# A change to a kernel

A Trainium2 kernel in raw Bass. Each change is traced through the code before it is run; then its result is given, and at the end why.

## The inputs

From the reference program:

~~~python
D_MODEL = 1024
BATCH = 1
SEQ = 1024
DEPTH = 1
N_MEM = 256
EPS = 1e-5
NEG_INF = -1e30
H_A = 8
HD_A = 64
D_A = H_A * HD_A
WIN_DIL = ((128, 1), (512, 4), (2048, 16))
BLK = 128
D_B = D_MODEL - D_A
S5_CH = 16
S5_G = D_B // S5_CH
S5_P = 64
D_IN = 3 * D_A + D_B
NUM_BUCKETS = 32
REL_MAX_DIST = 2048
H_X = 4
HD_X = 128
D_X = H_X * HD_X
N_EXPERTS = 32
TOP_K = 4
D_FF = D_MODEL
SWIGLU_ALPHA = 1.702
SWIGLU_LIMIT = 7.0
MOE_BLOCK = 128
kernel_name = "hybrid_dilated_s5_moe_trunk"
_drawn_inputs = setup_inputs
def setup_inputs(seed: int = 0) -> dict:
    key = jax.random.key(seed)
    ks = iter(jax.random.split(key, 40))
    def nrm(shape, scale):
        return scale * jax.random.normal(next(ks), shape, jnp.float32)
    def gain(shape):
        return 1.0 + nrm(shape, 0.01)
    L = DEPTH
    n_idx = jnp.arange(S5_P, dtype=jnp.float32)
    return {
        "x": nrm((BATCH, SEQ, D_MODEL), 1.0),
        "mem": nrm((BATCH, N_MEM, D_MODEL), 1.0),
        "rel_bias": nrm((NUM_BUCKETS, H_A), 0.2),
        "norm_mix": gain((L, D_MODEL)),
        "w_in": nrm((L, D_MODEL, D_IN), D_MODEL ** -0.5),
        "s5_a_re": -0.5 + nrm((L, S5_G, S5_P), 0.01),
        "s5_a_im": math.pi * n_idx + nrm((L, S5_G, S5_P), 0.01),
        "s5_b_re": nrm((L, S5_G, S5_P, S5_CH), (2 * S5_CH) ** -0.5),
        "s5_b_im": nrm((L, S5_G, S5_P, S5_CH), (2 * S5_CH) ** -0.5),
        "s5_c_re": nrm((L, S5_G, S5_CH, S5_P), (2 * S5_P) ** -0.5),
        "s5_c_im": nrm((L, S5_G, S5_CH, S5_P), (2 * S5_P) ** -0.5),
        "s5_log_dt": jax.random.uniform(next(ks), (L, S5_G), jnp.float32,
                                        math.log(1e-3), math.log(1e-1)),
        "s5_d": nrm((L, D_B), 1.0),
        "w_glu": nrm((L, D_B, D_B), D_B ** -0.5),
        "b_glu": nrm((L, D_B), 0.01),
        "g_out_attn": gain((L, D_A)),
        "g_out_ssm": gain((L, D_B)),
        "w_out": nrm((L, D_MODEL, D_MODEL), D_MODEL ** -0.5),
        "norm_xattn": gain((L, D_MODEL)),
        "norm_mem": gain((L, D_MODEL)),
        "w_xq": nrm((L, D_MODEL, D_X), D_MODEL ** -0.5),
        "w_xkv": nrm((L, D_MODEL, 2 * D_X), D_MODEL ** -0.5),
        "w_xo": nrm((L, D_X, D_MODEL), D_X ** -0.5),
        "norm_moe": gain((L, D_MODEL)),
        "w_router": nrm((L, D_MODEL, N_EXPERTS), D_MODEL ** -0.5),
        "b_router": nrm((L, N_EXPERTS), 0.01),
        "w1": nrm((L, N_EXPERTS, D_MODEL, 2 * D_FF), D_MODEL ** -0.5),
        "b1": nrm((L, N_EXPERTS, 2 * D_FF), 0.01),
        "w2": nrm((L, N_EXPERTS, D_FF, D_MODEL), D_FF ** -0.5),
        "b2": nrm((L, N_EXPERTS, D_MODEL), 0.01),
        "norm_final": gain((D_MODEL,)),
    }
def setup_inputs(seed=0):
    import zlib
    import numpy as np
    out = dict(_drawn_inputs(seed))
    spreads = {}
    factors = {'s5_a_re': 64.0,
     'b_glu': 5.786,
     'g_out_attn': 3.736,
     'g_out_ssm': 3.739,
     'norm_xattn': 8.0,
     'norm_mem': 8.0,
     'b1': 64.0,
     'b2': 64.0,
     'norm_final': 30.762,
     'norm_moe': 8.0,
     'b_router': 8.0}
    for name, (base, spread) in spreads.items():
        noise = np.random.default_rng([zlib.crc32(name.encode()), seed]).standard_normal(out[name].shape)
        drawn = base * np.exp(spread * noise) if base else spread * noise
        out[name] = __import__('jax').numpy.asarray(drawn.astype(out[name].dtype))
    for name, factor in factors.items():
        out[name] = (out[name] * factor).astype(out[name].dtype)
    return out
~~~

## The kernel

This version passes the check below. Parts that the changes do not touch are left out, as marked.

~~~python
import math
from collections import namedtuple
from contextlib import ExitStack
import numpy as np
import concourse.bass as bass
from concourse import mybir
F32 = mybir.dt.float32
I32 = mybir.dt.int32
U32 = mybir.dt.uint32
ACT = mybir.ActivationFunctionType
ALU = mybir.AluOpType
AX = mybir.AxisListType
P = 128
# ... lines 14 to 16 left out
NB = S // P
# ... lines 18 to 24 left out
D_B = D - D_A
MB = D_B // P
# ... lines 27 to 39 left out
SLOT_WIDTH = tuple(RANK_WIDTH[r] for r in RANK)
# ... lines 41 to 65 left out
        self.eng, self.sem, self.n = eng, sem, 0
# ... lines 67 to 70 left out
    def link(self, ins):
        self.eng.wait_ge(self.sem, self.step(ins))
def memory(nc, ctx):
    m = {}
    def at(name, kib, shape, dt=F32):
# ... lines 76 to 78 left out
    at("uT", 0, [P, MB, S])
# ... lines 80 to 85 left out
    at("sqa", 16, [P, D_A // P, S])
# ... lines 87 to 106 left out
    small("g_ob", [P, MB])
    small("bglu", [P, MB])
    small("dskip", [P, G])
    small("ss", [P, 32])
    small("rs", [P, 32])
    small("ones", [P, P])
# ... lines 113 to 154 left out
    at("wglu", 130, [P, MB, 512])
# ... lines 156 to 158 left out
    at("yT", 162, [P, MB, T, J])
    at("gate_s", 178, [P, MB, S])
    at("ybT", 80, [P, MB, S])
    at("sq", 16, [P, MB, S])
# ... lines 163 to 239 left out
def root(nc, m, ch, col, width, n=1):
    cols = slice(col, col + n)
    ch.link(nc.gpsimd.tensor_scalar(m.ss[:, cols], m.ss[:, cols], width * EPS, None, ALU.add))
    ch.link(nc.gpsimd.tensor_tensor(m.rs[:, cols], m.ss[:, cols], m.half[:, 0:1].to_broadcast([P, n]), ALU.pow))
    return nc.gpsimd.tensor_scalar(m.rs[:, cols], m.rs[:, cols], math.sqrt(width), None, ALU.mult)
def phase_abc(nc, block, m, a, sem):
    x_in = [sem(f"x_in{b}") for b in range(NB)]
    mem_in, par_in, c_in, b_in, gain_in, mix_in, bn_in, oh_in = (
        sem(n) for n in ("mem_in", "par_in", "c_in", "b_in", "gain_in", "mix_in", "bn_in", "oh_in"))
    wa_in = [sem(f"wa_in{i}") for i in range(6)]
    line_out, skewed, u_out, U_in, zero_ok, pad_out, k_out, m1_in = (
        sem(n) for n in ("line_out", "skewed", "u_out", "U_in", "zero_ok", "pad_out", "k_out", "m1_in"))
# ... lines 252 to 256 left out
        sem(n) for n in ("lam_ok", "lam_act", "lam_inv", "s5_step", "prep_ok", "tables_ok", "bt_ok", "cp_step"))
    scan_step, ones_row = sem("scan_step"), sem("ones_row")
    scored, maxed, exped, den_step, divided, probs_t, near_ok, far_t, far_ok, valued, squares, normed = (
        sem(n) for n in ("scored", "maxed", "exped", "den_step", "divided", "probs_t", "near_ok", "far_t", "far_ok", "valued", "squares", "normed"))
# ... lines 261 to 265 left out
    banks, at = [], {}
    def plan(name, who):
        at[name] = len(banks)
        banks.append(who)
    for half in range(2):
        for k in range(KC):
            plan(("x", half, k), "act" if k % 2 == 0 else "dve")
        plan(("rsb", half), "dve")
        if half == 0:
            for n in range(3):
                plan(("line", n), "dve")
    plan("prm", "act")
    plan(("c", 0), "act")
    plan(("c", 1), "act")
    plan("b1", "act")
    plan("b2", "act")
    for k in range(KC):
        plan(("mem", k), "act" if k % 2 == 0 else "dve")
    plan(("bm", 0), "act")
    plan(("bm", 1), "act")
    for q in range(8):
        plan(("v", 0, q), "act")
        plan(("v", 1, q), "dve")
        if q + 2 < 8:
            plan(("bm", q + 2), "act")
    for q in range(8):
        plan(("k", q), "act")
    for q in range(8):
        plan(("y", q), "dve")
# ... lines 295 to 303 left out
    tiles = [(hp, b) for hp in range(H_A // 2) for b in range(NB)]
# ... lines 305 to 396 left out
    def _(act):
        act.dma_start(m.ohb[:], a.onehot).then_inc(oh_in, 16)
        act.dma_start(m.rb[0:NUM_BUCKETS], a.rel_bias).then_inc(oh_in, 16)
        def square(b, row):
            if b:
                act.wait_ge(squared, b)
            nc.scalar.activation(m.junk[:], row, ACT.Square, accum_out=m.ss[:, b:b + 1]).then_inc(squared, 1)
# ... lines 404 to 407 left out
        def plain(name, dst, src):
            g = at[name]
            act.wait_ge(t_full, g + 1)
            return nc.scalar.activation(dst, src(t_bank(g)), ACT.Copy).then_inc(t_act, 1)
# ... lines 412 to 439 left out
        for b in range(2):
            i = VM0 + b
            act.wait_ge(p_full, i + 1)
            nc.scalar.activation(m.vm[:, b, :], p_bank(i), ACT.Copy).then_inc(p_act, 1)
        def bm_out(q):
# ... lines 445 to 447 left out
            nc.scalar.activation(m.Bm[:, q % 2, :, 0:P], src, ACT.Copy)
            nc.scalar.activation(m.Bm[:, q % 2, :, P:P + ST], src[:, :, 0:ST], ACT.Copy).then_inc(t_act, 1)
# ... lines 450 to 457 left out
        for b in range(NB):
# ... lines 459 to 462 left out
            nc.scalar.activation(m.v[:, b, :], p_bank(i), ACT.Identity, scale=m.rs[:, b:b + 1]).then_inc(p_act, 1)
        def exps(t):
            hp, b = tiles[t]
            lo = first(b)
            for e in range(2):
# ... lines 468 to 474 left out
                col = 2 * (t % 4) + e
                nc.scalar.activation(m.pr[:, t % 2, e, lo:BIAS], m.sc[:, t % 2, e, lo:BIAS], ACT.Exp, bias=m.neg[:, col:col + 1], scale=-1.0,
                                     accum_out=m.den[:, col:col + 1]).then_inc(exped, 1)
        def near(t):
# ... lines 479 to 485 left out
            nc.scalar.activation(dst, src, ACT.Copy).then_inc(near_ok, 1)
        def squares_of(hp):
            act.wait_ge(valued, 9 * hp + 9)
            for half in range(2):
                nc.scalar.activation(m.sqa[:, hp, 512 * half:512 * half + 512], m.ps[:, 6 + half, :], ACT.Square).then_inc(squares, 1)
# ... lines 491 to 499 left out
    def _(dve):
# ... lines 501 to 513 left out
        def diagonals(half):
            if half:
                dve.wait_ge(t_full, at[("rsb", 0)] + 1)
            for n in range(4):
                b = 4 * half + n
                dve.wait_ge(rooted, b + 1)
                nc.vector.tensor_scalar(m.diag[:, n, :], m.ident[:], m.rs[:, b:b + 1], None, ALU.mult).then_inc(diag_ok, 1)
# ... lines 521 to 534 left out
        def cp_of(t):
# ... lines 536 to 540 left out
            cp.link(nc.vector.tensor_tensor(m.Cp[:, :, t * CH:(t + 1) * CH], s0, s1, ALU.add))
# ... lines 542 to 562 left out
        for b in range(N_MEM // P):
            dve.wait_ge(rooted, NB + b + 1)
            nc.vector.tensor_scalar(m.memrow[:, b], m.memrow[:, b], m.rs[:, NB + b:NB + b + 1], None, ALU.mult).then_inc(scaled, 1)
# ... lines 566 to 598 left out
        for q in range(8):
            g = at[("y", q)]
            dve.wait_ge(t_full, g + 1)
            for n in range(4):
                w = 4 * q + n
                last = nc.vector.scalar_tensor_tensor(out=m.U[:, w, :], in0=m.U[:, w, :], scalar=m.dskip[:, w:w + 1],
                                                      in1=t_bank(g)[:, n * P:(n + 1) * P], op0=ALU.mult, op1=ALU.add)
# ... lines 606 to 611 left out
        ch = Chain(dve, den_step)
        def maxima(t):
            hp, b = tiles[t]
            lo = first(b)
            if b == 0:
                dve.wait_ge(bias_in[hp], 16 * 24)
# ... lines 618 to 620 left out
            for e in range(2):
                col = 2 * (t % 4) + e
                nc.vector.tensor_tensor_reduce(out=m.sc[:, t % 2, e, lo:BIAS], in0=m.ps[:, 2 * (t % 2) + e, lo:BIAS], in1=m.bias[hp][:, e, lo:BIAS],
                                               scale=-1.0, scalar=3.0e38, op0=ALU.add, op1=ALU.min, accum_out=m.neg[:, col:col + 1]).then_inc(maxed, 1)
        def divide(t):
# ... lines 626 to 629 left out
            for e in range(2):
                col = 2 * (t % 4) + e
                pr = m.pr[:, t % 2, e, lo:BIAS]
                nc.vector.tensor_scalar(pr, pr, m.den[:, col:col + 1], None, ALU.mult).then_inc(divided, 1)
        def far(t):
            hp, b = tiles[t]
# ... lines 636 to 639 left out
            if b == 2 and hp >= 2:
                dve.wait_ge(valued, 9 * (hp - 1))
# ... lines 642 to 644 left out
            dst = m.prF[hp % 2]
            last = nc.vector.tensor_copy(dst[0:rows, :, :, b - 2, :], src[0:rows, 0])
            if b >= 6:
                rows = 32 * (b - 5)
                last = nc.vector.tensor_copy(m.prG[hp % 2][0:rows, :, :, b - 6, :], src[0:rows, 1])
            last.then_inc(far_ok, 1)
        def out_of(hp):
            dve.wait_ge(valued, 9 * hp + 9)
            dve.wait_ge(squares, 2 * hp + 2)
            for half in range(2):
                nc.vector.tensor_scalar(m.yaT[:, hp, 512 * half:512 * half + 512], m.ps[:, 6 + half, :], m.g_oa[:, hp:hp + 1], None, ALU.mult).then_inc(normed, 1)
# ... lines 656 to 667 left out
    def _(pe):
        group, product = [0], [0]
        def put(emit):
            g = group[0]
# ... lines 672 to 674 left out
            group[0] += 1
# ... lines 676 to 697 left out
        def rsb_(half):
            pe.wait_ge(diag_ok, 4 * half + 4)
            put(lambda out: nc.tensor.matmul(out, m.ones[:], m.diag[:].rearrange("p n t -> p (n t)"), start=True, stop=True))
# ... lines 701 to 778 left out
        def scores(t):
            hp, b = tiles[t]
            if t >= 2:
                pe.wait_ge(maxed, 2 * (t - 1))
            for e in range(2):
                rows, out = slice(ST * e, ST * e + ST), m.ps[:, 2 * (t % 2) + e, :]
                keys = slice((b - 1) * P if b else 0, (b + 1) * P)
                last = nc.tensor.matmul(out[:, BIAS - (2 * P if b else P):BIAS], m.qT[rows, hp, b * P:(b + 1) * P], m.kT[rows, hp, keys], start=True, stop=True)
            if b >= 2:
                for g in range(4):
                    for e in range(2):
                        rows, out = slice(ST * e, ST * e + ST), m.ps[32 * g:32 * g + 32, 2 * (t % 2) + e, first(b):BIAS - 2 * P]
                        keys = m.kT[rows, hp, 0:(b - 1) * P].rearrange("p (b g i) -> p b g i", g=4, i=32)[:, :, g]
                        last = nc.tensor.matmul(out.rearrange("p (b i) -> p b i", i=32), m.qT[rows, hp, b * P + 32 * g:b * P + 32 * g + 32], keys, start=True, stop=True)
# ... lines 793 to 811 left out
        def values(t):
            hp, b = tiles[t]
            pe.wait_ge(near_ok, t + 1)
            if b == 0 and hp:
                pe.wait_ge(normed, 2 * hp)
            for s in range(2) if b else (1,):
                for e in range(2):
                    h, out = 2 * hp + e, m.ps[ST * e:ST * e + ST, 6 + b // 4, (b % 4) * P:(b % 4 + 1) * P]
# ... lines 820 to 822 left out
        def far_values(hp):
            pe.wait_ge(far_zero, 5)
            pe.wait_ge(far_ok, 6 * hp + 6)
            pe.wait_ge(vfar_in, 16 * 24)
            for g in range(4):
                for c, lo, hi in ((0, 2, 4), (0, 4, 8), (1, 6, 8)):
                    for e in range(2):
                        h, probs = 2 * hp + e, (m.prF if c == 0 else m.prG)[hp % 2]
# ... lines 831 to 850 left out
    def _(pool):
# ... lines 852 to 855 left out
        nc.gpsimd.memset(m.ones[:], 1.0).then_inc(ident_ok, 1)
        ch = Chain(pool, s5_step)
# ... lines 858 to 862 left out
        tt, ts = nc.gpsimd.tensor_tensor, nc.gpsimd.tensor_scalar
# ... lines 864 to 867 left out
        pool.sem_inc(lam_ok, 1)
# ... lines 869 to 873 left out
        ch.link(ts(lam[:, 10, :], lam[:, 10, :], MAGIC, None, ALU.add))
        ch.link(ts(lam[:, 10, :], lam[:, 10, :], MAGIC, None, ALU.subtract))
        src = lam[:, 4, :]
        for c in (c1, c2, c3):
            ch.link(ts(lam[:, 11, :], lam[:, 10, :], c, None, ALU.mult))
            ch.link(tt(lam[:, 6, :], src, lam[:, 11, :], ALU.subtract))
# ... lines 880 to 883 left out
        ch.link(ts(lam[:, 7, :], lam[:, 6, :], math.pi / 2, None, ALU.add))
        ch.link(tt(lam[:, 7, :], lam[:, 7, :], lam[:, 11, :], ALU.add))
        ch.link(ts(lam[:, 7, :], lam[:, 7, :], top, -top, ALU.min, ALU.max))
        pool.sem_inc(lam_ok, 1)
        pool.wait_ge(lam_act, 4)
        ch.link(tt(lam[:, 14, :], lam[:, 5, :], lam[:, 9, :], ALU.mult))
        ch.link(tt(lam[:, 15, :], lam[:, 5, :], lam[:, 8, :], ALU.mult))
        ch.link(ts(lam[:, 3, :], lam[:, 14, :], -1.0, None, ALU.add))
        ch.link(tt(lam[:, 6, :], lam[:, 0, :], lam[:, 0, :], ALU.mult))
        ch.link(tt(lam[:, 7, :], lam[:, 1, :], lam[:, 1, :], ALU.mult))
        ch.link(tt(lam[:, 6, :], lam[:, 6, :], lam[:, 7, :], ALU.add))
        pool.sem_inc(lam_ok, 1)
        ch.link(tt(lam[:, 7, :], lam[:, 3, :], lam[:, 0, :], ALU.mult))
        ch.link(tt(lam[:, 8, :], lam[:, 15, :], lam[:, 1, :], ALU.mult))
        ch.link(tt(lam[:, 7, :], lam[:, 7, :], lam[:, 8, :], ALU.add))
        pool.wait_ge(lam_inv, 1)
        ch.link(tt(lam[:, 12, :], lam[:, 7, :], lam[:, 6, :], ALU.mult))
        ch.link(tt(lam[:, 7, :], lam[:, 15, :], lam[:, 0, :], ALU.mult))
        ch.link(tt(lam[:, 8, :], lam[:, 3, :], lam[:, 1, :], ALU.mult))
        ch.link(tt(lam[:, 7, :], lam[:, 7, :], lam[:, 8, :], ALU.subtract))
        ch.link(tt(lam[:, 5, :], lam[:, 7, :], lam[:, 6, :], ALU.mult))
# ... lines 905 to 908 left out
        pool.sem_inc(prep_ok, 1)
# ... lines 910 to 919 left out
        for n in range(1, T):
            re, im = Pw[:, n, 0, :], Pw[:, n, 1, :]
            ch.link(tt(t0, re, ar, ALU.mult))
            ch.link(tt(t1, im, ai, ALU.mult))
            ch.link(tt(Pw[:, n + 1, 0, :], t0, t1, ALU.subtract))
            ch.link(tt(t0, re, ai, ALU.mult))
            ch.link(tt(t1, im, ar, ALU.mult))
            ch.link(tt(Pw[:, n + 1, 1, :], t0, t1, ALU.add))
# ... lines 928 to 937 left out
            ch.link(ts(dst, Pw[half, T, 1, :], sign, None, ALU.mult))
        pool.sem_inc(tables_ok, 1)
        wide = [P, G, CH]
        def over(v):
            return v.unsqueeze(2).to_broadcast(wide)
        s0, s1 = (m.tmp[:, i, :].rearrange("p (g c) -> p g c", c=CH) for i in range(2))
        pool.wait_ge(b_in, 64)
        Br, Bi = m.Bri[:, 0], m.Bri[:, 1]
        ch.link(tt(s0, Br, over(zr), ALU.mult))
        ch.link(tt(s1, Bi, over(zi), ALU.mult))
        ch.link(tt(m.bb[:, 0], s0, s1, ALU.subtract))
        ch.link(tt(s0, Br, over(zi), ALU.mult))
        ch.link(tt(s1, Bi, over(zr), ALU.mult))
        ch.link(tt(m.bb[:, 1], s0, s1, ALU.add))
        pool.wait_ge(t_full, at[("x", 1, KC - 1)] + 1)
        for s in range(T):
            ch.link(tt(s0, m.bb[:, 0], over(G12[:, 0, T - 1 - s, :]), ALU.mult))
            ch.link(tt(s1, m.bb[:, 1], over(G12[:, 1, T - 1 - s, :]), ALU.mult))
            ch.link(tt(m.BT[:, :, s * CH:(s + 1) * CH], s0, s1, ALU.add))
        pool.sem_inc(bt_ok, 1)
        pool.wait_ge(cp_step, 27)
        ch.link(nc.gpsimd.memset(m.V[:, 0], 0.0))
        t0, t1 = m.scan_t[:, 0], m.scan_t[:, 1]
        a8 = m.a8[:].rearrange("p (k r) g -> p k r g", k=2)
        t_copied(pool, at[("v", 0, 7)])
        t_copied(pool, at[("v", 1, 7)])
        for j in range(J):
            now, nxt = m.V[:, j], m.V[:, j + 1]
            if j:
                pool.wait_ge(scan_step, 4 * j)
            tt(m.scan_t[:], now.unsqueeze(1).to_broadcast([P, 2, 2, G]), a8, ALU.mult).then_inc(scan_step, 1)
            pool.wait_ge(scan_step, 4 * j + 1)
            tt(nxt, nxt, t0, ALU.add).then_inc(scan_step, 1)
# ... lines 971 to 982 stand in the diff
    def plan(name, count, by):
        at[name] = len(groups)
        groups.extend(by if isinstance(by, list) else [by] * count)
    both = ["act", "dve"]
    plan("Y", 8, "dve")
# ... lines 988 to 995 stand in the diff
        plan(("S", blk), 2, "act")
    for blk in range(9):
        if blk < 8:
            plan(("T", blk), 2, both)
        if blk + 2 < 8:
            plan(("S", blk + 2), 2, "act")
# ... lines 1002 to 1007 stand in the diff
        eng.wait_ge(d_dve if groups[i] == "dve" else d_act, groups[:i + 1].count(groups[i]))
    def scaled_copy(who, i, dst, src, g):
        if who == "act":
            nc.scalar.activation(dst, src, ACT.Identity, scale=g).then_inc(d_act, 1)
        else:
            nc.vector.tensor_scalar(dst, src, g, None, ALU.mult).then_inc(d_dve, 1)
    def spread_copy(who, eng, name, i):
        n = at[name] + i
        if groups[n] != who:
            return
        eng.wait_ge(filled, n + 1)
        half, k = divmod(i, 8)
        if name == "HT":
            scaled_copy(who, n, m.hT[:, k, half * 512:(half + 1) * 512], bank(n), m.g_x[:, k:k + 1])
        else:
            c, half = divmod(i, 2)
            scaled_copy(who, n, m.qxT[:, c, half * 512:(half + 1) * 512], bank(n), 1.0)
    blocks = [(hd, half) for hd in range(H_X) for half in range(2)]
    scale_x = HD_X ** -0.5
    @block.sync
    def _(sp):
        for n in range(2):
            sp.dma_start(m.wo_a[:, n], chunked(a.w_out[0:D_A], slice(512 * n, 512 * n + 512))).then_inc(wout_in[n], 16)
        for g in range(4):
            sp.dma_start(m.h[32 * g:32 * g + 32], a.x.rearrange("(b i g) d -> g i b d", g=4, i=32)[g]).then_inc(h_in, 16)
        for n in range(2):
            sp.dma_start(m.wo_b[:, n], chunked(a.w_out[D_A:D], slice(512 * n, 512 * n + 512))).then_inc(wout2_in, 16)
        sp.dma_start(m.wglu[:], a.w_glu.rearrange("(k p) n -> p k n", p=P)).then_inc(wglu_in, 16)
        sp.wait_ge(gelued, 8)
        for t in range(T):
            sp.dma_start(a.y_dram[:, :, t, :].rearrange("g c j -> c g j"), m.U[t * CH:(t + 1) * CH]).then_inc(yg_out, 16)
        sp.wait_ge(yg_out, 16 * T)
        sp.dma_start(m.yT[:], a.y_dram.rearrange("(m g) c t j -> (g c) m t j", m=MB)).then_inc(y_in, 16)
        sp.wait_ge(filled, at["GL"])
        sp.dma_start(m.wxq[:], chunked(a.w_xq, slice(0, 512))).then_inc(wxq_in, 16)
        sp.wait_ge(gated, 8)
        sp.dma_start(m.wxo[:], a.w_xo.rearrange("(k p) n -> p k n", p=P)).then_inc(wxo_in, 16)
    @block.tensor
    def _(pe):
        count = [0]
        def group(emit):
            i = count[0]
            if i >= 8:
                copied(pe, i - 8)
            emit(bank(i)).then_inc(filled, 1)
            count[0] += 1
        def product(weights, moving, width, kc):
            def emit(out):
                for k in range(kc):
                    last = nc.tensor.matmul(out[:, 0:width], weights(k), moving(k), start=(k == 0), stop=(k == kc - 1))
                return last
            group(emit)
        def transposes(sources):
            def emit(out):
                for n, src in enumerate(sources):
                    last = nc.tensor.transpose(out[:, n * P:(n + 1) * P], src, m.ident[:])
                return last
            group(emit)
        def emit_y(q):
            def emit(out):
                for n in range(4):
                    last = nc.tensor.matmul(out[:, n * P:(n + 1) * P], m.Cp[:, 4 * q + n, CH:CH + P], m.V[:, 0:J, 0, 4 * q + n],
                                            start=True, stop=True)
                return last
# ... lines 1072 to 1079 stand in the diff
        group(lambda out: sums(out, m.sqa))
        for n in range(2):
            pe.wait_ge(wout_in[n], 16)
        for b in range(NB):
            for n in range(2):
                product(lambda k: m.yaT[:, k, b * P:(b + 1) * P], lambda k: m.wo_a[:, n, k, :], 512, 4)
        pe.wait_ge(wglu_in, 16)
        pe.wait_ge(y_in, 16)
        yflat = m.yT[:].rearrange("p m t j -> p m (t j)")
# ... lines 1089 to 1099 stand in the diff
            pe.wait_ge(xn_ready, 4 * (half + 1))
            for k in range(KC):
                transposes([(m.xn, m.xnb)[half][:, n, k * P:(k + 1) * P] for n in range(4)])
        copied(pe, at["HT"] + 14)
        copied(pe, at["HT"] + 15)
        pe.wait_ge(wxq_in, 16)
        for c in range(H_X):
            for half in range(2):
                product(lambda k: m.wxq[:, k, c * P:(c + 1) * P], lambda k: m.hT[:, k, half * 512:(half + 1) * 512], 512, KC)
        copied(pe, at["XQ"] + 6)
        copied(pe, at["XQ"] + 7)
        def emit_scores(blk):
            hd, half = blocks[blk]
            for pair in range(2):
                def emit(out):
                    for n in range(2):
                        q = 4 * half + 2 * pair + n
                        last = nc.tensor.matmul(out[:, n * N_MEM:(n + 1) * N_MEM], m.qxT[:, hd, q * P:(q + 1) * P], m.kmT[:, hd, :],
                                                start=True, stop=True)
                    return last
                group(emit)
        emit_scores(0)
        emit_scores(1)
        for blk in range(9):
            if blk < 8:
                pe.wait_ge(px_ready, blk + 1)
                for c in range(2):
                    transposes([m.px[:, 4 * (blk % 2) + n, c * P:(c + 1) * P] for n in range(4)])
            if blk + 2 < 8:
                emit_scores(blk + 2)
            if blk:
                hd, half = blocks[blk - 1]
                for c in range(2):
                    copied(pe, at[("T", blk - 1)] + c)
                product(lambda k: m.vm[:, k, hd * P:(hd + 1) * P], lambda k: m.pxT[:, (blk - 1) % 2, k, :], 512, 2)
        copied(pe, at[("O", 7)])
        pe.wait_ge(wxo_in, 16)
        for b in range(NB):
            for n in range(2):
                product(lambda k: m.oT[:, k, b * P:(b + 1) * P], lambda k: m.wxo[:, k, n * 512:(n + 1) * 512], 512, H_X)
    @block.vector
    def _(dve):
        ch = Chain(dve, step_dve)
        for q in range(8):
            n = at["Y"] + q
            dve.wait_ge(filled, n + 1)
            yg = m.U[:, 4 * q:4 * q + 4, :]
            nc.vector.tensor_tensor(yg, bank(n).rearrange("p (g j) -> p g j", g=4), yg, ALU.add).then_inc(d_dve, 1)
        dve.wait_ge(filled, at["SA"] + 1)
# ... lines 1149 to 1159 stand in the diff
        for i in range(16):
            add_to_h("PA", i, 10)
        dve.wait_ge(y_in, 16)
        for i in range(8):
            c, half = divmod(i, 2)
            copied(dve, at["GL"] + i)
            dst = m.ybT[:, c, :].rearrange("p (b g jj i) -> p i g b jj", b=NB, g=4, jj=16, i=2)[:, half]
            nc.vector.tensor_tensor(dst, m.yT[:, c, 4 * half:4 * half + 4, :].rearrange("p g (b jj) -> p g b jj", b=NB),
                                    m.gate_s[:, c, half * 512:(half + 1) * 512].rearrange("p (g b jj) -> p g b jj", g=4, b=NB),
                                    ALU.mult).then_inc(gated, 1)
        for c in range(MB):
            dve.wait_ge(sq_b, c + 1)
            nc.vector.tensor_scalar(m.ybT[:, c, :], m.ybT[:, c, :], m.g_ob[:, c:c + 1], None, ALU.mult).then_inc(scaled_b, 1)
        dve.wait_ge(filled, at["SS"] + 1)
        nc.vector.tensor_copy(m.ss[:, 18:26], bank(at["SS"])[:, 0:NB]).then_inc(d_dve, 1)
        dve.wait_ge(rooted_d, 2)
        copied(dve, at["PA"] + 15)
        def norm(b):
            dve.wait_ge(rooted_d, 3 + b)
            dst = (m.xn, m.xnb)[b // 4][:, b % 4, :]
            nc.vector.tensor_scalar(dst, m.h[:, b], m.rs[:, b:b + 1], None, ALU.mult).then_inc(xn_ready, 1)
        for b in range(NB):
            for n in range(2):
                add_to_h("PB", 2 * b + n, 18)
            if b >= 2:
                norm(b - 2)
        norm(NB - 2)
        norm(NB - 1)
        for i in range(16):
            spread_copy("dve", dve, "HT", i)
        for i in range(8):
            spread_copy("dve", dve, "XQ", i)
        def softmax_front(blk):
            cols = slice(4 * (blk % 2), 4 * (blk % 2) + 4)
            for pair in range(2):
                g = at[("S", blk)] + pair
                dve.wait_ge(filled, g + 1)
                ch.step(nc.vector.reduce_max(m.negx[:, cols][:, 2 * pair:2 * pair + 2], bank(g).rearrange("p (n k) -> p n k", n=2), AX.X))
            dve.wait_ge(ch.sem, ch.n)
            nc.vector.tensor_scalar(m.negx[:, cols], m.negx[:, cols], -scale_x, None, ALU.mult).then_inc(maxed_x, 1)
        def softmax_back(blk):
            cols = slice(4 * (blk % 2), 4 * (blk % 2) + 4)
            dve.wait_ge(exped_x, 4 * blk + 4)
            ch.link(nc.vector.reciprocal(m.denx[:, cols], m.denx[:, cols]))
            px = m.px[:, cols, :]
            nc.vector.tensor_tensor(px, px, m.denx[:, cols].unsqueeze(2).to_broadcast([P, 4, N_MEM]), ALU.mult).then_inc(px_ready, 1)
        softmax_front(0)
        softmax_front(1)
        softmax_back(0)
        for blk in range(9):
            if blk < 8:
                g = at[("T", blk)] + 1
                dve.wait_ge(filled, g + 1)
                if blk >= 2:
                    dve.wait_ge(filled, at[("O", blk - 2)] + 1)
                nc.vector.tensor_copy(m.pxT[:, blk % 2, 1, :], bank(g)).then_inc(d_dve, 1)
            if blk + 1 < 8:
                softmax_back(blk + 1)
            if blk + 2 < 8:
                softmax_front(blk + 2)
            if blk:
                hd, half = blocks[blk - 1]
# ... lines 1222 to 1228 stand in the diff
            if b >= 4:
                dve.wait_ge(rooted_d, 2 + NB + b - 4 + 1)
                nc.vector.tensor_scalar(m.xn[:, b - 4, :], m.h[:, b - 4], m.rs[:, b - 4:b - 3], None, ALU.mult)
    @block.scalar
    def _(act):
        ch = Chain(act, step_act)
        for q in range(8):
            copied(act, at["Y"] + q)
            yg = m.U[:, 4 * q:4 * q + 4, :]
            nc.scalar.activation(yg, yg, ACT.Gelu).then_inc(gelued, 1)
        for i in range(8):
            c, half = divmod(i, 2)
            act.wait_ge(filled, at["GL"] + i + 1)
            nc.scalar.activation(m.gate_s[:, c, half * 512:(half + 1) * 512], bank(at["GL"] + i), ACT.Sigmoid,
                                 bias=m.bglu[:, c:c + 1]).then_inc(d_act, 1)
        for c in range(MB):
# ... lines 1245 to 1251 stand in the diff
            spread_copy("act", act, "HT", i)
        for i in range(8):
            spread_copy("act", act, "XQ", i)
        def exps(blk):
            act.wait_ge(maxed_x, blk + 1)
            if blk >= 2:
                act.wait_ge(filled, at[("T", blk - 2)] + 2)
            for n in range(4):
                i = 4 * blk + n
                src = bank(at[("S", blk)] + n // 2)[:, (n % 2) * N_MEM:(n % 2 + 1) * N_MEM]
                ch.link(nc.scalar.activation(m.px[:, i % 8, :], src, ACT.Exp, scale=scale_x,
                                             bias=m.negx[:, i % 8:i % 8 + 1], accum_out=m.denx[:, i % 8:i % 8 + 1]))
                act.sem_inc(exped_x, 1)
                if n % 2:
                    act.sem_inc(d_act, 1)
        exps(0)
        exps(1)
        for blk in range(8):
            g = at[("T", blk)]
            act.wait_ge(filled, g + 1)
            if blk >= 2:
                act.wait_ge(filled, at[("O", blk - 2)] + 1)
            nc.scalar.activation(m.pxT[:, blk % 2, 0, :], bank(g), ACT.Copy).then_inc(d_act, 1)
            if blk + 2 < 8:
                exps(blk + 2)
        for b in range(NB):
            copied(act, at["XO"] + 2 * b + 1)
            ch.link(nc.scalar.activation(m.junkd[:], m.h[:, b], ACT.Square, accum_out=m.ss[:, b:b + 1]))
            act.sem_inc(sq_h, 1)
    @block.gpsimd
    def _(pool):
# ... lines 1283 to 1288 stand in the diff
            pool.wait_ge(sq_h, b + 1)
            root(nc, m, ch, b, D).then_inc(rooted_d, 1)
        pool.wait_ge(xn_ready, NB)
        for b in range(NB):
            pool.wait_ge(sq_h, NB + b + 1)
            root(nc, m, ch, b, D).then_inc(rooted_d, 1)
def phase_e(nc, block, m, a, sem):
    wr_in, acc_out, xn_out = sem("wr_in"), sem("acc_out"), sem("xn_out")
    xn3, step_dve = sem("xn3"), sem("step_dve_e")
    filled, e_act, e_dve = sem("filled_e"), sem("e_act"), sem("e_dve")
    consts, diffed, exped, mask_ok, onehots, sorted_ok = (sem(n) for n in ("consts", "diffed", "exped_e", "mask_ok", "onehots", "sorted_ok"))
    HT, LG, LT, RK, LS = 0, 16, 18, 19, 21
    PAIRS = NB * TOPK
    def copied(eng, i):
        if i < HT + 16:
            eng.wait_ge(e_act if i % 2 == 0 else e_dve, i // 2 + 1)
        else:
            eng.wait_ge(e_dve, 8 + i - LG + 1)
    def bank(i):
        return m.ps[:, i % 8, :]
    @block.sync
    def _(sp):
        sp.dma_start(a.acc_dram[0:S].rearrange("(b p) d -> p b d", p=P), m.h[:]).then_inc(acc_out, 16)
        sp.dma_start(a.acc_dram[S:S + WIN].rearrange("(b p) d -> p b d", p=P), m.h[:, 0:WIN // P]).then_inc(acc_out, 16)
        for half in range(2):
            if half:
                sp.wait_ge(xn3, 4)
            sp.dma_start(a.xn_dram[512 * half:512 * half + 512].rearrange("(b p) d -> p b d", p=P), (m.xn, m.xnb)[half][:]).then_inc(xn_out, 16)
        sp.wait_ge(acc_out, 32)
        sp.wait_ge(xn_out, 32)
        sp.wait_ge(xn3, 4)
        sp.wait_ge(filled, 18)
        sp.wait_ge(sorted_ok, 1)
# ... lines 1322 to 1326 left out
    def _(act):
        act.dma_start(m.wr[:], a.w_router.rearrange("(k p) n -> p k n", p=P)).then_inc(wr_in, 16)
        act.dma_start(m.br[:], a.b_router.rearrange("(n a) -> n a", a=1)).then_inc(wr_in, 16)
        for i in range(0, 16, 2):
            half, k = divmod(i, 8)
            act.wait_ge(filled, i + 1)
# ... lines 1333 to 1336 left out
    def _(pe):
        for half in range(2):
            if half:
                pe.wait_ge(xn3, 4)
            for k in range(KC):
                i = 8 * half + k
                if i >= 8:
                    copied(pe, i - 8)
                for n in range(4):
                    last = nc.tensor.transpose(bank(i)[:, n * P:(n + 1) * P], (m.xn, m.xnb)[half][:, n, k * P:(k + 1) * P], m.ident[:])
                last.then_inc(filled, 1)
# ... lines 1348 to 1350 left out
        for half in range(2):
# ... lines 1352 to 1354 left out
            last.then_inc(filled, 1)
        for b in range(NB):
            if b % 4 == 0:
                copied(pe, LG + b // 4)
            last = nc.tensor.transpose(bank(LT)[:, b * E:(b + 1) * E], m.logitT[:, b * P:(b + 1) * P], m.ident[0:E, 0:E])
        last.then_inc(filled, 1)
# ... lines 1361 to 1363 left out
        nc.tensor.matmul(bank(RK)[:, 0:NB * E], m.tri[:], mask, start=True, stop=True).then_inc(filled, 1)
        nc.tensor.matmul(bank(RK + 1)[:, 0:NB * E], m.ones[:], mask, start=True, stop=True).then_inc(filled, 1)
        for n in range(PAIRS):
            pe.wait_ge(onehots, 3 * (n + 1))
            nc.tensor.matmul(bank(LS), m.lo[:, n % 4, :], m.hi[:, n % 4].rearrange("p a w -> p (a w)"),
                             start=(n == 0), stop=(n == PAIRS - 1)).then_inc(filled, 1)
    @block.vector
    def _(dve):
        ch = Chain(dve, step_dve)
        v = nc.vector
        for b in range(4, NB):
            v.tensor_scalar(m.xnb[:, b - 4, :], m.h[:, b], m.rs[:, b:b + 1], None, ALU.mult).then_inc(xn3, 1)
        for i in range(1, 16, 2):
            half, k = divmod(i, 8)
            dve.wait_ge(filled, i + 1)
            v.tensor_scalar(m.hT[:, k, half * 512:(half + 1) * 512], bank(i), m.g_moe[:, k:k + 1], None, ALU.mult).then_inc(e_dve, 1)
        dve.wait_ge(wr_in, 32)
        for half in range(2):
            dve.wait_ge(filled, LG + half + 1)
            v.tensor_scalar(m.logitT[:, half * 512:(half + 1) * 512], bank(LG + half)[0:E, :], m.br[:], None, ALU.add).then_inc(e_dve, 1)
        dve.wait_ge(filled, LT + 1)
# ... lines 1385 to 1408 left out
        dve.wait_ge(filled, RK + 2)
        ch.link(v.memset(m.pref[:, 0, :], 0.0))
        for b in range(NB):
            ch.link(v.tensor_tensor(m.pref[:, b + 1, :], m.pref[:, b, :], bank(RK + 1)[:, b * E:(b + 1) * E], ALU.add))
        ch.link(v.tensor_tensor(m.rank[:].rearrange("p b e -> p (b e)"), bank(RK)[:, 0:NB * E],
                                m.pref[:, 0:NB, :].rearrange("p b e -> p (b e)"), ALU.add))
        key = (m.key[:, 0], m.key[:, 1])
        ch.link(v.scalar_tensor_tensor(out=key[0], in0=m.pref[0:1, NB, :], scalar=float(E), in1=m.rev[:], op0=ALU.mult, op1=ALU.add))
# ... lines 1417 to 1434 left out
        ch.link(v.scalar_tensor_tensor(out=hif.rearrange("p (b k) -> p b k", k=TOPK), in0=m.idxf[:, :, 0:TOPK], scalar=float(S // P),
                                       in1=rk.rearrange("p (b k) -> p b k", k=TOPK), op0=ALU.mult, op1=ALU.add))
        dve.wait_ge(xn_out, 32)
        for n in range(PAIRS):
            if n >= 4:
                dve.wait_ge(filled, RK + 2 + n - 3)
# ... lines 1441 to 1444 left out
        dve.wait_ge(filled, LS + PAIRS)
# ... lines 1446 to 1449 left out
        ch.link(v.scalar_tensor_tensor(out=m.list_t[:, 1], in0=empty, scalar=4096.0, in1=tok, op0=ALU.mult, op1=ALU.add))
        ch.link(v.tensor_scalar(m.idx_g[:], m.list_t[:, 1], -1.0, None, ALU.add))
        ch.link(v.tensor_tensor(empty, empty, m.dumpid[:], ALU.mult))
        ch.link(v.tensor_tensor(empty, empty, tok, ALU.add))
        ch.link(v.tensor_scalar(m.idx_s[:], empty, -1.0, None, ALU.add))
    @block.gpsimd
    def _(pool):
# ... lines 1457 to 1464 left out
        for width in sorted(set(RANK_WIDTH)):
            run = slice(RANK_WIDTH.index(width), RANK_WIDTH.index(width) + RANK_WIDTH.count(width))
# ... lines 1467 to 1499 left out
def phase_f(nc, block, m, a, sem):
# ... lines 1501 to 1510 left out
        sem(n) for n in ("l2_full", "l2_dve", "o_ready", "idx_ok", "col_ok", "init_f", "need_ok"))
    more = {n: sem("more_" + n) for n in ("idx", "in", "xt", "xc", "w", "row", "l1", "glu", "sig", "act", "at", "ac", "l2", "o", "out", "free", "seen")}
    groups, at = [], {}
    def plan(name, who):
        at[name] = len(groups)
        groups.append(who)
    def plan_x(s):
        for half in range(tiles_of[s]):
            plan(("X", s, half, 0), "dve")
            plan(("X", s, half, 1), "act")
    plan_x(0)
    for s in range(E):
        if s and wide[s - 1]:
            for i in range(4):
                plan(("O", s - 1, i), "out")
        if not wide[s]:
            plan(("A", s, 0), "act")
            plan(("A", s, 1), "act")
# ... lines 1529 to 1605 left out
    def _(pool):
# ... lines 1607 to 1635 left out
        def scatter(s):
            for half in range(tiles_of[s]):
# ... lines 1638 to 1644 left out
                pool.indirect_dma_start(a.acc_dram, bass.IndirectOffsetOnAxis(m.sx[0:rows, s % 3, half:half + 1], 0), orow[q % 2][0:rows, :], None,
                                        bounds_check=last_row, oob_is_err=True, compute_op=ALU.add).then_inc(scattered[q % 2], 16)
# ... lines 1647 to 1663 left out
        with pool.If(pool.snap(flag, min_val=0, max_val=1) > 0):
            count, left = pool.alloc_register("count_pool"), pool.alloc_register("left_pool")
            pool.reg_mov(count, 0)
            with pool.Fori(0, E) as s:
                with pool.Fori(0, NB) as w:
                    pool.reg_load(left, m.need[0:1, bass.ds(s * NB + w, 1)])
                    with pool.If(pool.snap(left, min_val=0, max_val=1) > 0):
                        n = pool.snap(count, min_val=0, max_val=E * NB)
                        pool.wait_ge(more["idx"], n * 2 + 2)
                        pool.sem_inc(more["seen"], 1)
# ... lines 1674 to 1676 left out
                        pool.sem_inc(more["seen"], 1)
                        pool.indirect_dma_start(a.acc_dram, bass.IndirectOffsetOnAxis(m.sx[:, 0, 0:1], 0), m.orow0[:], None,
                                                bounds_check=last_row, oob_is_err=True, compute_op=ALU.add).then_inc(more["out"], 16)
                        pool.wait_ge(more["out"], n * 16 + 16)
                        pool.sem_inc(more["free"], 1)
# ... lines 1682 to 1686 left out
    def _(pe):
        group = [0]
        def put(emit):
            n = group[0]
# ... lines 1691 to 1693 left out
            group[0] += 1
# ... lines 1695 to 1721 left out
        def narrow(s):
# ... lines 1723 to 1727 left out
            for r in range(4):
                k = 2 if r >= 2 else 1
                last = nc.tensor.matmul(m.ps[:, r, :], m.ones[32 * r:32 * r + k, :], m.brow[32 * r:32 * r + k, s % 2, :],
# ... lines 1731 to 1747 left out
            for n in range(2):
                last = nc.tensor.matmul(m.ps[:, 4 + n, :], m.ones[32 * n:32 * n + 1, :], m.crow[32 * n:32 * n + 1, s % 2, :],
# ... lines 1750 to 1826 left out
        with pe.If(pe.snap(flag, min_val=0, max_val=1) > 0):
            count, left = pe.alloc_register("count_pe"), pe.alloc_register("left_pe")
            pe.reg_mov(count, 0)
            with pe.Fori(0, E) as s:
                with pe.Fori(0, NB) as w:
                    pe.reg_load(left, m.need[0:1, bass.ds(s * NB + w, 1)])
                    with pe.If(pe.snap(left, min_val=0, max_val=1) > 0):
# ... lines 1834 to 1842 left out
                        for r in range(4):
                            k = 2 if r >= 2 else 1
                            nc.tensor.matmul(m.ps[:, r, :], m.ones[32 * r:32 * r + k, :], m.brow[32 * r:32 * r + k, NARROW % 2, :],
# ... lines 1846 to 1857 left out
                        for r in range(2):
                            nc.tensor.matmul(m.ps[:, 4 + r, :], m.ones[32 * r:32 * r + 1, :], m.crow[32 * r:32 * r + 1, NARROW % 2, :],
# ... lines 1860 to 1871 left out
    def _(dve):
# ... lines 1873 to 1888 left out
        def link(ins):
            steps[0] += 1
            ins.then_inc(step_f, 1)
            dve.wait_ge(step_f, steps[0])
# ... lines 1893 to 1907 left out
        def broad(s):
            C, col = SLOT_WIDTH[s], s % 3
            dve.wait_ge(col_ok, 2 * wide[:s + 1].count(True))
            def front(j):
# ... lines 1912 to 1915 left out
                v.tensor_scalar(m.glu[:, b, i * WIN:i * WIN + C], bank[:, 0:C], m.b1s[:, col, j:j + 1], LIMIT, ALU.add, ALU.min).then_inc(glu_ok, 1)
                v.tensor_scalar(m.lin[:, b, i * WIN:i * WIN + C], bank[:, WIN:WIN + C], m.b1s[:, col, JF + j:JF + j + 1], LIMIT + 1, ALU.add, ALU.min).then_inc(l1_free, 1)
# ... lines 1918 to 1931 left out
            return C, col
        def second(s, C, col):
            if s and wide[s - 1]:
                dve.wait_ge(t_full, at[("O", s - 1, 3)] + 1)
            for j in range(KC):
                dve.wait_ge(l2_full, l2_before[s] + j + 1)
                v.tensor_scalar(m.outT[:, j, 0:C], m.ps[:, 4 + j % 2, 0:C], m.b2s[:, col, j:j + 1], None, ALU.add).then_inc(l2_dve, 1)
        v.tensor_scalar(lin_bias, lin_bias, 1.0, None, ALU.add).then_inc(init_f, 1)
# ... lines 1940 to 1945 left out
        link(v.scalar_tensor_tensor(out=m.lim[:], in0=start, scalar=float(P), in1=width, op0=ALU.add, op1=ALU.is_gt))
# ... lines 1947 to 1950 left out
        for s in range(E):
            if wide[s]:
                C, col = broad(s)
                if s + 1 < E:
                    x_out(s + 1)
                second(s, C, col)
# ... lines 1957 to 1963 left out
        with dve.If(dve.snap(flag, min_val=0, max_val=1) > 0):
# ... lines 1965 to 1968 left out
            dve.sem_inc(more["free"], 1)
            with dve.Fori(0, E) as s:
                dve.reg_load(reg, m.slot_e[0:1, bass.ds(s, 1)])
                with dve.Fori(0, NB) as w:
                    dve.reg_load(left, m.need[0:1, bass.ds(s * NB + w, 1)])
                    with dve.If(dve.snap(left, min_val=0, max_val=1) > 0):
                        n = dve.snap(count, min_val=0, max_val=E * NB)
                        col = dve.snap(reg, min_val=0, max_val=E - 1) * NB + w
                        dve.wait_ge(more["free"], n + 1)
                        held, mv = m.mask[:, 0:1], m.mask[:, 1:2]
                        v.tensor_copy(m.gs[:, 0, 0:1], m.gate_l[:, bass.ds(col, 1)]).then_inc(more["glu"], 1)
                        v.tensor_tensor(held, m.at_row[:, bass.ds(w, 1)], m.widths[:, bass.ds(s, 1)], ALU.is_lt).then_inc(more["glu"], 1)
                        v.tensor_tensor(mv, m.dumpid[:, 0:1], m.idx_s[:, bass.ds(col, 1)], ALU.subtract).then_inc(more["glu"], 1)
# ... lines 1982 to 1985 left out
                        v.tensor_tensor(m.gx[:, 0, 0:1], held, m.idx_g[:, bass.ds(col, 1)], ALU.add).then_inc(more["idx"], 1)
                        v.tensor_tensor(m.sx[:, 0, 0:1], mv, m.idx_s[:, bass.ds(col, 1)], ALU.add).then_inc(more["idx"], 1)
# ... lines 1988 to 2008 left out
    def _(act):
# ... lines 2010 to 2040 left out
        def act_out(s, c):
            g = at[("A", s, c)]
            act.wait_ge(t_full, g + 1)
            nc.scalar.activation(m.actT[:, 4 * c:4 * c + 4, 0:P], t_bank(g).rearrange("p (k t) -> p k t", t=P), ACT.Copy).then_inc(t_act, 1)
# ... lines 2045 to 2093 left out
def phase_g(nc, block, m, a, sem):
# ... lines 2095 to 2106 left out
    def _(act):
        ch = Chain(act, act_g)
        act.dma_start(m.gfin[:], a.norm_final.rearrange("(a n) -> a n", a=1).to_broadcast([P, D])).then_inc(g_in, 16)
        for b in range(NB):
            act.wait_ge(f_in[b], 16)
            ch.link(nc.scalar.activation(m.jf[:], m.fin[:, b], ACT.Square, accum_out=m.ss[:, b:b + 1]))
            act.sem_inc(sq_f, 1)
    @block.gpsimd
    def _(pool):
        ch = Chain(pool, step_g)
# ... lines 2117 to 2120 left out
    def _(dve):
        dve.wait_ge(g_in, 16)
        for b in range(NB):
            dve.wait_ge(root_f, b + 1)
            nc.vector.scalar_tensor_tensor(out=m.fout[:, b], in0=m.fin[:, b], scalar=m.rs[:, b:b + 1], in1=m.gfin[:],
# ... lines 2126 to 2136 left out
            def sem(name):
                held.append(nc.alloc_semaphore(name=name))
                return held[-1]
# ... lines 2140 to 2168 left out
~~~

## The check

Each version is built for the chip and then run in the instruction-level simulator with its race detector on. The run must end, and the outputs must be finite and agree with the reference within bounds. A version can fail by a data race, a semaphore race, a deadlock, NaN or inf, wrong values, a read of memory that it has not written, or a refusal by the build. The simulator fills memory that was never written with NaN and refuses most reads of bytes that still belong to an earlier tile.

## Change 1, to the kernel above

~~~diff
--- before.py
+++ after.py
@@ -971,12 +971,16 @@
             pool.wait_ge(scan_step, 4 * j + 2)
             tt(nxt[:, 0], nxt[:, 0], t1[:, 1], ALU.add).then_inc(scan_step, 1)
             tt(nxt[:, 1], nxt[:, 1], t1[:, 0], ALU.add).then_inc(scan_step, 1)
+        for hp in range(1, 4):
+            pool.wait_ge(squares, 2 * hp + 2)
+            ch.link(tt(m.sqa[:, 0], m.sqa[:, 0], m.sqa[:, hp], ALU.add))
 def phase_d(nc, block, m, a, sem):
     wglu_in, wout_in, h_in, yg_out, y_in = sem("wglu_in"), [sem("wout_in0"), sem("wout_in1")], sem("h_in"), sem("yg_out"), sem("y_in")
     wxq_in, wxo_in, wout2_in = sem("wxq_in"), sem("wxo_in"), sem("wout2_in")
     filled, d_act, d_dve = sem("filled"), sem("d_act"), sem("d_dve")
     gelued, sq_b, sq_h, rooted_d, step_pool, step_dve, step_act = (
         sem(n) for n in ("gelued", "sq_b", "sq_h", "rooted_d", "step_pool", "step_dve", "step_act"))
+    summed = sem("summed")
     gated, scaled_b, h_ready, xn_ready, maxed_x, exped_x, px_ready, y_added = (
         sem(n) for n in ("gated", "scaled_b", "h_ready", "xn_ready", "maxed_x", "exped_x", "px_ready", "y_added"))
     groups, at = [], {}
@@ -988,8 +992,9 @@
     plan("SA", 1, "dve")
     plan("PA", 16, "dve")
     plan("GL", 8, "act")
+    plan("PB", 4, "dve")
     plan("SS", 1, "dve")
-    plan("PB", 16, "dve")
+    plan("PB2", 12, "dve")
     plan("HT", 16, both * 8)
     plan("XQ", 8, both * 4)
     for blk in range(2):
@@ -1002,6 +1007,8 @@
         if blk:
             plan(("O", blk - 1), 1, "dve")
     plan("XO", 16, "dve")
+    def index(name, i):
+        return at["PB2"] + i - 4 if name == "PB" and i >= 4 else at[name] + i
     def bank(i):
         return m.ps[:, i % 8, :]
     def copied(eng, i):
@@ -1072,8 +1079,7 @@
             group(emit)
         def sums(out, squares):
             for b in range(NB):
-                for c in range(4):
-                    last = nc.tensor.matmul(out[:, b:b + 1], squares[:, c, b * P:(b + 1) * P], m.ones[:, 0:1], start=(c == 0), stop=(c == 3))
+                last = nc.tensor.matmul(out[:, b:b + 1], squares[:, 0, b * P:(b + 1) * P], m.ones[:, 0:1], start=True, stop=True)
             return last
         for q in range(8):
             emit_y(q)
@@ -1089,11 +1095,12 @@
         for c in range(MB):
             for half in range(2):
                 product(lambda k: m.wglu[:, k, c * P:(c + 1) * P], lambda k: yflat[:, k, half * 512:(half + 1) * 512], 512, MB)
-        pe.wait_ge(sq_b, MB)
-        group(lambda out: sums(out, m.sq))
         pe.wait_ge(scaled_b, MB)
         pe.wait_ge(wout2_in, 32)
         for b in range(NB):
+            if b == 2:
+                pe.wait_ge(summed, 1)
+                group(lambda out: sums(out, m.sq))
             for n in range(2):
                 product(lambda k: m.ybT[:, k, b * P:(b + 1) * P], lambda k: m.wo_b[:, n, k, :], 512, 4)
         for half in range(2):
@@ -1149,11 +1156,11 @@
         nc.vector.tensor_copy(m.ss[:, 10:18], bank(at["SA"])[:, 0:NB]).then_inc(d_dve, 1)
         def add_to_h(name, i, col):
             b, n = divmod(i, 2)
-            dve.wait_ge(filled, at[name] + i + 1)
+            dve.wait_ge(filled, index(name, i) + 1)
             out = m.h[:, b, n * 512:(n + 1) * 512]
             if col is None:
-                return nc.vector.tensor_tensor(out, out, bank(at[name] + i), ALU.add).then_inc(d_dve, 1)
-            return nc.vector.scalar_tensor_tensor(out=out, in0=bank(at[name] + i), scalar=m.rs[:, col + b:col + b + 1], in1=out,
+                return nc.vector.tensor_tensor(out, out, bank(index(name, i)), ALU.add).then_inc(d_dve, 1)
+            return nc.vector.scalar_tensor_tensor(out=out, in0=bank(index(name, i)), scalar=m.rs[:, col + b:col + b + 1], in1=out,
                                                   op0=ALU.mult, op1=ALU.add).then_inc(d_dve, 1)
         dve.wait_ge(h_in, 64)
         dve.wait_ge(rooted_d, 1)
@@ -1222,7 +1229,7 @@
                 g = at[("O", blk - 1)]
                 dve.wait_ge(filled, g + 1)
                 nc.vector.tensor_copy(m.oT[:, hd, half * 512:(half + 1) * 512], bank(g)).then_inc(d_dve, 1)
-        copied(dve, at["PB"] + 15)
+        copied(dve, index("PB", 15))
         for b in range(NB):
             for n in range(2):
                 add_to_h("XO", 2 * b + n, None)
@@ -1245,7 +1252,7 @@
             act.wait_ge(gated, 2 * (c + 1))
             nc.scalar.activation(m.sq[:, c, :], m.ybT[:, c, :], ACT.Square).then_inc(sq_b, 1)
         for b in range(NB):
-            copied(act, at["PB"] + 2 * b + 1)
+            copied(act, index("PB", 2 * b + 1))
             ch.link(nc.scalar.activation(m.junkd[:], m.h[:, b], ACT.Square, accum_out=m.ss[:, b:b + 1]))
             act.sem_inc(sq_h, 1)
         for i in range(16):
@@ -1283,6 +1290,10 @@
         ch = Chain(pool, step_pool)
         copied(pool, at["SA"])
         root(nc, m, ch, 10, D_A, NB).then_inc(rooted_d, 1)
+        for c in range(1, MB):
+            pool.wait_ge(sq_b, c + 1)
+            ch.link(nc.gpsimd.tensor_tensor(m.sq[:, 0], m.sq[:, 0], m.sq[:, c], ALU.add))
+        pool.sem_inc(summed, 1)
         copied(pool, at["SS"])
         root(nc, m, ch, 18, D_B, NB).then_inc(rooted_d, 1)
         for b in range(NB):
~~~

### Trace

1. The diff, hunk by hunk.
 - Pool, end of `phase_abc`: three adds fold `m.sqa[:, 1..3]` into `m.sqa[:, 0]`, gated by `squares`.
 - `phase_d` semaphores: new `summed`.
 - Group plan: `PB` becomes 4 groups before `SS`, then `PB2` holds 12.
 - `index(name, i)` maps PB numbers 4 to 15 into `PB2`.
 - `sums`: one matmul per column `b`, on chunk 0 only.
 - PE: the `SS` group moves into the PB loop at `b == 2`, behind `summed` instead of `sq_b`.
 - DVE `add_to_h`, `copied(dve, index("PB", 15))` and ACT `copied(act, index("PB", 2 * b + 1))`: renumbered.
 - Pool in `phase_d`: three adds fold `m.sq[:, 1..3]` into `m.sq[:, 0]`, then `summed` is raised.

2. The fold of `sqa`. ACT writes `m.sqa[:, hp, ...]` twice per hp, each with `.then_inc(squares, 1)`. The Pool waits are 4, 6 and 8 for hp = 1, 2, 3. At 4 both halves of chunks 0 and 1 are complete, since all the increments come from one engine whose queue the Trainium skill (PSUM page) calls strict FIFO. At 8 chunk 3 is complete. Each add goes through `ch.link`, so the next add reads a finished chunk 0, which also satisfies the skill's rule that Pool cores are not ordered by program order alone. All operands are SBUF, legal for Pool. Could this wait block the scan? The loop stands after the `j` loop and nothing on Pool follows it in this phase, so the scan does not wait on it.

3. The new `sums`. Chunk 0 now holds the sum of four chunks, and the matmul against `m.ones[:, 0:1]` sums the 128 partitions. The total over 512 features is the old one, added in another order. Each `start=True` clears bits in the bank, but every column is completed by a single matmul, so nothing is lost. Values hold here.

4. The fold of `sq`. `m.sq` shares offset 16 with `m.sqa`. ACT writes `m.sq[:, c, :]` only after `gated`, which follows the GL gates, which PE produces after the SA group read `sqa`; that order is unchanged. Pool waits `sq_b` 2, 3, 4 before reading chunks 1, 2, 3. The last `ch.link` waits for completion, then `pool.sem_inc(summed, 1)`. PE waits `summed` before reading chunk 0. This path closes, and dropping the PE wait on `sq_b` is covered by it, because `summed` implies `sq_b` at 4.

5. Group numbers under the new plan: Y is 0 to 7, SA is 8, PA 9 to 24, GL 25 to 32, PB 33 to 36, SS 37, PB2 38 to 49, HT from 50. PE emission: at b = 0 and 1 four products, groups 33 to 36; at b = 2 the SS group, 37; then 38 to 49. This agrees with the plan. `index("PB", 3)` is 36, `index("PB", 4)` is 38 and `index("PB", 15)` is 49. The PE side and the names agree.

6. Can PE reach SS without DVE? `group` waits `copied(pe, i - 8)`. For 33 to 37 that is groups 25 to 29, all GL on ACT, thresholds on `d_act`. `scaled_b` at 4 comes from DVE, whose scaling loop stands before its SS copy. So PE fills 33 to 37 and `filled` reaches 38.

7. Does the order of DVE increments on `d_dve` still match the plan? The rule is `groups[:i + 1].count(groups[i])`. The dve groups before 33 are 8 + 1 + 16 = 25. Hence PB 33 to 36 have thresholds 26 to 29, and SS at 37 has 30. The DVE stream, which the diff leaves in place, runs: scaling of `ybT`, `dve.wait_ge(filled, at["SS"] + 1)`, that is 38, then `tensor_copy(m.ss[:, 18:26], ...)` with `d_dve` +1, then `dve.wait_ge(rooted_d, 2)`, `copied(dve, at["PA"] + 15)`, and only then the loop with `add_to_h("PB", ...)`. The SS copy is therefore the 26th increment, while its planned threshold is 30.

8. Who waits for that threshold? Pool runs `copied(pool, at["SS"])`, now `wait_ge(d_dve, 30)`, before `root(nc, m, ch, 18, D_B, NB).then_inc(rooted_d, 1)`. Earlier, `copied(pool, at["SA"])` asks for 9 and gives the first `rooted_d`; the fold and `summed` follow without trouble. Pool then stands at `d_dve >= 30`.

9. Could anything else raise `d_dve` from 26 to 30? The printed increments in `phase_d` are by DVE alone: the Y additions (8), the SA copy (1), `add_to_h`, the SS copy, and later copies. After the SS copy DVE stands at `rooted_d >= 2`. The next increments, PB 0 to 3, lie behind that wait. The other `rooted_d` increments are later on Pool, behind the same `copied`. So DVE waits for Pool's second root, and Pool waits for four additions that DVE issues after that root. In the passing plan SS was group 33 with threshold 26, which the SS copy met exactly; moving `SS` behind four PB groups raised it by four without moving the copy.

10. The other engines at that moment. PE fills 38 to 40 against GL groups 30 to 32. Group 41 asks `copied(pe, 33)`, threshold 26, which the SS copy meets in place of PB 0. PE then writes bank 1, which still holds the unread PB 0 product. That is a lost release, but the conflicting DVE read of bank 1 is never issued, since DVE is already parked. Group 42 asks for 27 and stops. ACT asks `copied(act, index("PB", 1))`, threshold 27, and stops as well. Every engine is then blocked.

11. Weighing. The two folds, the shortened sums and the PE renumbering close. The premature release of bank 1 is a real hazard on paper, yet its reader lies beyond the blocked wait. The cycle of `rooted_d >= 2` on DVE against `d_dve >= 30` on Pool depends on no timing and is met on every schedule, before any PB addition. The forecast is a run that never ends.

Verdict before the run: it deadlocks (chance of passing: 2 in 100).

### Result

The version deadlocked.

~~~text
DeadlockException: Deadlock detected!
simulate(): machine quiescent with 54 timeline(s) still parked — deadlock:
  core 0 I-4588: parked on SemWait { wait: SyncWait { sync_type: semaphore, id: 125, ant_name: Some("d_dve"), wait_mode: sem_ge_imm, wait_value: Some(27), wait_reg: None }, receive_overhead_ns: 29 }
  core 0 I-5127: parked on SemWait { wait: SyncWait { sync_type: semaphore, id: 129, ant_name: Some("rooted_d"), wait_mode: sem_ge_imm, wait_value: Some(2), wait_reg: None }, receive_overhead_ns: 11 }
  core 0 I-5401: parked on SemWait { wait: SyncWait { sync_type: semaphore, id: 125, ant_name: Some("d_dve"), wait_mode: sem_ge_imm, wait_value: Some(27), wait_reg: None }, receive_overhead_ns: 8 }
[cut]
~~~

## Trying a fix

Steps 7 to 10 found it: `rooted_d` 2 is DVE's wait, and the two `d_dve` 27 waits fit PE and ACT; Pool's `d_dve` 30 falls in the cut. `SS` must leave the `d_dve` count: on ACT its release matches its plan and the moved group stays.

~~~diff
--- before.py
+++ after.py
@@ -994,5 +994,5 @@
     plan("GL", 8, "act")
     plan("PB", 4, "dve")
-    plan("SS", 1, "dve")
+    plan("SS", 1, "act")
     plan("PB2", 12, "dve")
     plan("HT", 16, both * 8)
@@ -1178,6 +1178,4 @@
             dve.wait_ge(sq_b, c + 1)
             nc.vector.tensor_scalar(m.ybT[:, c, :], m.ybT[:, c, :], m.g_ob[:, c:c + 1], None, ALU.mult).then_inc(scaled_b, 1)
-        dve.wait_ge(filled, at["SS"] + 1)
-        nc.vector.tensor_copy(m.ss[:, 18:26], bank(at["SS"])[:, 0:NB]).then_inc(d_dve, 1)
         dve.wait_ge(rooted_d, 2)
         copied(dve, at["PA"] + 15)
@@ -1252,4 +1250,6 @@
             act.wait_ge(gated, 2 * (c + 1))
             nc.scalar.activation(m.sq[:, c, :], m.ybT[:, c, :], ACT.Square).then_inc(sq_b, 1)
+        act.wait_ge(filled, at["SS"] + 1)
+        nc.scalar.activation(m.ss[:, 18:26], bank(at["SS"])[:, 0:NB], ACT.Copy).then_inc(d_act, 1)
         for b in range(NB):
             copied(act, index("PB", 2 * b + 1))
~~~

ACT releases GL at `d_act` 1 to 8 and SS at 9, which Pool needs for the second `rooted_d`. DVE then issues PB 0 to 3 as `d_dve` 26 to 29 and `PB2` from 30, so each bank release is true. ACT waits for `filled` 38, which PE reaches on GL releases, `scaled_b` and `summed`. Later `d_act` counts move by one on both sides. The remaining risk is a hidden race from the folds over left-out placements. Chance of passing: 90 in 100.

The patched version passed the check.

The run confirms that the cycle is gone and that the folded sums give values within bounds; the patched version was not run on a chip. The patch cures the fault: each copying engine's increments again follow the plan. It keeps both folds and the moved `SS` group, and gives up only the copy's place on DVE. ACT now waits for `SS` before its `PB` squares, which need the second root anyway.

## Why change 1 failed

The rule comes from the code: `copied` counts plan entries, so an engine's increments must follow plan order, and no wait ahead of an increment may depend on what that increment releases. In the passing kernel `SS` preceded all `PB` groups, as its DVE copy preceded their additions. The failing version would hang a chip too (not run): the Trainium skill's page on debugging hangs lists unsatisfiable semaphore waits as a cause.

The trace in hindsight. The forecast was right. Steps 7 to 9 decided it, and the recount agrees with them. Step 10's "Every engine is then blocked" has no printed support for the sync queue, whose printed waits are all met; it rests on the unprinted end of the block. The early release of bank 1 in step 10 is real in the failing version, but its late reader is never reached. The patched version lacks it, since there PB 0 is the 26th `d_dve` increment, as its plan counts it. Steps 2, 3 and 11 take the `sqa` fold as closed without naming a wait that orders Pool's last add before PE's `SA` group reads chunk 0. No such wait is printed, so that order rests on left-out lines at the phase boundary. The deadlock left the values after the folds unsettled for the failing version; the patched version, which keeps the folds, passed.

To carry over. When a group is moved in a plan whose wait thresholds are counted from plan order, recount the copying engine's increments in program order and check whether a wait between them depends on the moved group.
